# A change to a kernel

A Trainium2 kernel in raw Bass. Each change is traced through the code before it is run; then its result is given, and at the end why.

## The inputs

From the reference program:

~~~python
D_MODEL = 1024
BATCH = 1
SEQ = 1024
DEPTH = 1
N_MIXERS = 2
MLSTM_HEADS = 4
MLSTM_DK = 128
MLSTM_DV = D_MODEL // MLSTM_HEADS
MLSTM_CHUNK = 128
QK_WIDTH = MLSTM_HEADS * MLSTM_DK
V_WIDTH = MLSTM_HEADS * MLSTM_DV
N_GATE_COLS = 4 * MLSTM_HEADS
MLSTM_IN_WIDTH = 2 * QK_WIDTH + 2 * V_WIDTH + N_GATE_COLS
FORGET_BIAS = 3.0
POOL_WINDOWS = (2, 4, 8, 16)
POOL_GROUPS = len(POOL_WINDOWS)
POOL_GROUP_WIDTH = D_MODEL // POOL_GROUPS
D_FF = 4 * D_MODEL
PLE_DIM = 256
N_MLSTM_LAYERS = (DEPTH + N_MIXERS - 1) // N_MIXERS
N_POOL_LAYERS = DEPTH // N_MIXERS
EPS = 1e-6
RWKV_HEADS = 8
RWKV_HEAD_DIM = 64
RWKV_WIDTH = RWKV_HEADS * RWKV_HEAD_DIM
DECAY_LORA = 64
ICLR_LORA = 64
GN_EPS = 64e-5
ATT_HEADS = 8
ATT_HEAD_DIM = 64
ATT_WIDTH = ATT_HEADS * ATT_HEAD_DIM
KV_LATENT = 128
IDX_HEADS = 8
IDX_HEAD_DIM = 64
TOPK_MAX = 256
Q_BLOCK = 128
NUM_BUCKETS = 32
MAX_DISTANCE = 128
NORM_EPS = 1e-6
N_SHIFT = 3 * RWKV_WIDTH + DECAY_LORA + ICLR_LORA
N_IN = sum(COL_SIZES)
def setup_inputs(seed=0):
    out = dict(first_inputs(seed))
    for name, value in second_inputs(seed + 1).items():
        if name != "x":
            out[name + "_2"] = value
    return out
def setup_inputs(seed=0):
    import zlib
    import numpy as np
    out = dict(_drawn_inputs(seed))
    spreads = {}
    factors = {'norm_ple': 8.0,
     'ple_gate_b': 8.0,
     'ada_b_2': 5.023,
     'norm_g_2': 4.541,
     'w2_2': 5.173,
     'a0_2': 2.76,
     'k_k_2': 74.681,
     'k_a_2': 3.061,
     'lnx_g_2': 58.431,
     'lnx_b_2': 200.0,
     'kv_norm_g_2': 8.0,
     'w_uk_2': 4.048,
     'rel_bias_2': 23.42}
    for name, (base, spread) in spreads.items():
        noise = np.random.default_rng([zlib.crc32(name.encode()), seed]).standard_normal(out[name].shape)
        drawn = base * np.exp(spread * noise) if base else spread * noise
        out[name] = __import__('jax').numpy.asarray(drawn.astype(out[name].dtype))
    for name, factor in factors.items():
        out[name] = (out[name] * factor).astype(out[name].dtype)
    return out
~~~

## The kernel

This version passes the check below. Parts that the changes do not touch are left out, as marked.

~~~python
import numpy as np
import concourse.bass as bass
from concourse import mybir
from concourse.alu_op_type import AluOpType as ALU
F32 = mybir.dt.float32
F32R = mybir.dt.float32r
ACT = mybir.ActivationFunctionType
AX = mybir.AxisListType.X
P = 128
T = 1024
D = 1024
HALF = 512
# ... lines 13 to 20 left out
SLOTS = 4
# ... lines 22 to 110 left out
class Stream:
    def __init__(self, nc, m, name):
# ... lines 113 to 115 left out
        self.hi_ready = S(f"{name}_weights_hi")
        self.lo_ready = S(f"{name}_weights_lo")
# ... lines 118 to 120 left out
    def loads(self, sp, weights, units, others=None):
# ... lines 122 to 128 left out
        with sp.Fori(1, units // 2) as i:
            for s in range(2):
                sp.wait_ge(self.lo_ready, i * 2 + (s - 1))
                load(i * 2 + s, s)
        if units % 2:
            sp.wait_ge(self.lo_ready, units - 2)
            load(units - 1, 0)
    def hi(self, act, n, s):
        act.wait_ge(self.loaded[s], (n - s) * 8 + 16)
        act.wait_ge(self.products, n * 2)
        self.nc.scalar.copy(self.m.w_hi[:, s, :], self.m.w_raw[:, s, :]).then_inc(self.hi_ready, 1)
    def his(self, act, units):
        act.wait_ge(self.loaded[0], 16)
        self.nc.scalar.copy(self.m.w_hi[:, 0, :], self.m.w_raw[:, 0, :]).then_inc(self.hi_ready, 1)
# ... lines 143 to 147 left out
    def los(self, pool, units):
        m = self.m
        def lo(n, s):
            pool.wait_ge(self.hi_ready, n + 1)
            self.nc.gpsimd.tensor_tensor(m.w_lo[:, s, :], m.w_raw[:, s, :], m.w_hi[:, s, :].bitcast(F32),
                                         ALU.subtract).then_inc(self.lo_ready, 1)
# ... lines 154 to 167 left out
    def multiply(self, pe, units, hi, lo):
        def unit(n, s):
            pe.wait_ge(self.lo_ready, n + 1)
# ... lines 171 to 179 left out
    def drain(self, eng, hf, units, take, credit=2, per_unit=None):
# ... lines 181 to 190 left out
    st = Stream(nc, m, name)
# ... lines 192 to 218 left out
class Units:
    def __init__(self, nc, m, name, halves):
        S = new_semaphore(nc)
        self.nc, self.m, self.units = nc, m, len(halves)
        self.upto = [sum(halves[:n + 1]) for n in range(len(halves))]
        self.loaded = [S(f"{name}_loaded{q}") for q in range(SLOTS)]
        self.hi_ready, self.lo_ready = S(f"{name}_hi_ready"), S(f"{name}_lo_ready")
        self.products = S(f"{name}_half_products")
    def load(self, sp, n, weights):
        if n >= SLOTS:
            sp.wait_ge(self.products, self.upto[n - SLOTS])
        sp.dma_start(self.m.raw4[:, n % SLOTS, :], weights).then_inc(self.loaded[n % SLOTS], 16)
    def hi(self, act, n):
        act.wait_ge(self.loaded[n % SLOTS], 16 * (n // SLOTS + 1))
        self.nc.scalar.copy(self.m.hi4[:, n % SLOTS, :], self.m.raw4[:, n % SLOTS, :]).then_inc(self.hi_ready, 1)
    def lo(self, pool, n):
        pool.wait_ge(self.hi_ready, n + 1)
        self.nc.gpsimd.tensor_tensor(self.m.lo4[:, n % SLOTS, :], self.m.raw4[:, n % SLOTS, :],
                                     self.m.hi4[:, n % SLOTS, :].bitcast(F32), ALU.subtract).then_inc(self.lo_ready, 1)
    def tile_product(self, n, k, bank, hf, hi, lo):
        m, nc, s = self.m, self.nc, n % SLOTS
        w, out = slice(k * P, (k + 1) * P), m.ps[:, bank, :]
        nc.tensor.matmul(out, m.hi4[:, s, w], m.rounded(hi + k, half(hf)), start=(k == 0), stop=False)
        nc.tensor.matmul(out, m.hi4[:, s, w], m.rounded(lo + k, half(hf)), start=False, stop=False)
        return nc.tensor.matmul(out, m.lo4[:, s, w], m.rounded(hi + k, half(hf)), start=False, stop=(k == KT - 1))
    def half_product_at(self, pe, n, bank, hi_at, lo_at, ready=None):
        m, nc, s = self.m, self.nc, n % SLOTS
        out = m.ps[:, bank, :]
        pe.wait_ge(self.lo_ready, n + 1)
        for k in range(KT):
# ... lines 249 to 251 left out
            nc.tensor.matmul(out, m.hi4[:, s, w], hi_at(k), start=(k == 0), stop=False)
            nc.tensor.matmul(out, m.hi4[:, s, w], lo_at(k), start=False, stop=False)
            last = nc.tensor.matmul(out, m.lo4[:, s, w], hi_at(k), start=False, stop=(k == KT - 1))
        last.then_inc(self.products, 1)
    def half_product(self, pe, n, bank, hf, hi, lo, taken, before, ready=None):
        pe.wait_ge(self.lo_ready, n + 1)
# ... lines 258 to 286 left out
def mlstm_front(nc, m):
    S = new_semaphore(nc)
    earlier = len(IN_USE)
    st = Units(nc, m, "in", [2] * FRONT)
# ... lines 291 to 329 left out
    with nc.Block() as block:
        @block.sync
        def _(sp):
# ... lines 333 to 341 left out
            for n in range(2, FRONT):
# ... lines 343 to 349 left out
                elif n == 6:
# ... lines 351 to 356 left out
                elif n == 8:
# ... lines 358 to 365 left out
                elif n == 10:
# ... lines 367 to 373 left out
                elif n == 13:
                    sp.wait_ge(max_ready, 1)
                    sp.dma_start(m.d["scan_rows"][0], mx).then_inc(rows_stored, 16)
                elif n == 15:
# ... lines 378 to 387 left out
        def _(pe):
# ... lines 389 to 413 left out
            pe.wait_ge(st.lo_ready, 2)
# ... lines 415 to 519 left out
        def _(dve):
            step = Steps(dve, dstep)
            def rest_of_x(k):
                dve.wait_ge(x_hi, k + 1)
                dve.wait_ge(x_squared, k + 1)
                nc.vector.scalar_tensor_tensor(m.rounded(XR + k), m.chunk(XR + k), m.par("norm_mix", k),
                                               m.rounded(XF + k).bitcast(F32), ALU.mult, ALU.subtract).then_inc(x_lo, 1)
# ... lines 527 to 552 left out
            for n in range(1, FRONT):
# ... lines 554 to 563 left out
                if n == 3:
# ... lines 565 to 567 left out
                    step.done(nc.vector.scalar_tensor_tensor(lf, frow, 0.0, e1, ALU.min, ALU.subtract))
                    for rs, ts, _ in dirs:
                        step.done(nc.vector.tensor_tensor_scan(b[rs, ts], lf[rs, ts], zero[rs], 0.0, ALU.add, ALU.add))
                    step.done(nc.vector.tensor_tensor(g, irow, b, ALU.subtract))
# ... lines 572 to 603 left out
def mlstm_scan(nc, m):
    units = SCAN_UNITS
# ... lines 606 to 639 left out
    with nc.Block() as block:
        @block.sync
        def _(sp):
            for u in range(2, n_units + 2):
# ... lines 644 to 652 left out
                if n >= 0 and n % 2 == 0 and n < 2 * SLOTS:
# ... lines 654 to 816 left out
class Mlp:
# ... lines 818 to 828 left out
    def lo(self, f, i, o):
        return self.m.rounded(*quarter((OP_DOWN if f % 2 else OP_UP)[i], o))
# ... lines 831 to 834 left out
    def ring_hi(self, s):
        j = s % RING
        return self.m.hi4[:, j, 0:HALF] if j < SLOTS else self.m.rounded(RING_HIGH + j - SLOTS, half(0))
    def ring_lo(self, s):
        j = s % RING
        return self.m.hi4[:, j, HALF:2 * HALF] if j < SLOTS else self.m.rounded(RING_HIGH + j - SLOTS, half(1))
    def ring_raw(self, s):
        j = s % RING
        return self.m.wbuf[:, SLOTS + j, HALF:2 * HALF] if j < SLOTS else self.m.chunk(RING_HIGH + j - SLOTS, half(1))
    def a11(self, o):
        return self.m.raw4[:, o, 0:HALF]
    def a12(self, o):
        return self.m.raw4[:, o, HALF:2 * HALF]
# ... lines 848 to 886 left out
    hi, lo = {(0, 0): (B11, B21), (1, 0): (T2, OP_HI[0]), (1, 1): (T1, T3), (0, 1): (T4, B22)}[k // 4, hf]
# ... lines 888 to 891 left out
def rest_of_gate_input(nc, m, dve, k):
    dve.wait_ge(m.o_hi, k + 1)
    nc.vector.scalar_tensor_tensor(m.rounded(ORAW + k), m.chunk(ORAW + k), m.par("norm_mix", k),
                                   m.rounded(OX + k).bitcast(F32), ALU.mult, ALU.subtract).then_inc(m.o_lo, 1)
# ... lines 896 to 914 left out
def block_one_tail(nc, m):
    S = new_semaphore(nc)
    W0, P0, A0 = KT, 2 * KT, 4 * KT
    NA = 10
    st = m.tail
    J_W, J_P, J_A = 2 * W0, 2 * P0, 2 * P0 + 2 * KT
# ... lines 921 to 973 left out
    def source(n):
        if n < W0:
            return m.d["w_in"][FRONT + n]
        if n < P0:
            return m.d["w_out"][n - W0]
        if n < A0:
            return m.d["w_pgate"][(n - P0) % KT]
        return m.d["w_att"][ATT_ORDER[(n - A0) % NA]]
    with nc.Block() as block:
        @block.sync
        def _(sp):
# ... lines 985 to 993 left out
            def after_attention_unit(i):
# ... lines 995 to 1001 left out
                elif i == 2:
                    store_residual(0)
                elif i == 8:
                    sp.wait_ge(bias_copied, 1)
                    sp.dma_start(m.d["bias_rows"], brow).then_inc(bias_stored, 16)
                elif i == 10:
# ... lines 1008 to 1010 left out
                elif i == 12:
# ... lines 1012 to 1016 left out
                elif i == 11:
                    store_residual(1)
                elif i == 13:
                    sp.wait_ge(taken, J_A + NA + 2)
                    for q in range(2):
                        sp.dma_start(m.chunk(KD, rows=slice(64 * q, 64 * q + 64)), m.chunk(KW, rows=slice(0, 64))).then_inc(kd_loaded, 16)
            def load_top(f, o):
                if f == 0:
                    sp.wait_ge(st.products, st.upto[P0 - SLOTS + o])
# ... lines 1026 to 1029 left out
                sp.dma_start(m.raw4[:, o, :], m.d["w_mlp"][KT * f + o]).then_inc(mlp.top_loaded[o], 16)
# ... lines 1031 to 1078 left out
            for n in range(SLOTS, st.units):
                st.load(sp, n, source(n))
                if n == W0 + SLOTS - 1:
# ... lines 1082 to 1084 left out
                if n == P0 - 1:
                    feed_mlp()
                if n == P0 + SLOTS - 1:
# ... lines 1088 to 1092 left out
                after_attention_unit(n - SLOTS - A0)
# ... lines 1094 to 1097 left out
        def _(pe):
# ... lines 1099 to 1135 left out
            pe.wait_ge(st.lo_ready, 2)
# ... lines 1137 to 1146 left out
            for n in range(W0, P0):
                full(n, GH_T, GL_T, gated_ready if n == W0 else None)
            def wait_bank(f, i, o):
                t = taken_before(f)
                if f % 2 == 0:
# ... lines 1152 to 1156 left out
                    elif i == P2:
# ... lines 1158 to 1162 left out
                    elif i in (P5, P6):
                        pe.wait_ge(mlp.taken, t + o + 1)
                    elif i in (P7, P3):
# ... lines 1166 to 1168 left out
                else:
                    if i == P1:
                        pe.wait_ge(mlp.taken, t - PAIRS + o + 1)
                    elif i == P2:
# ... lines 1173 to 1176 left out
            def wait_operand(f, i, k):
                if is_split(f):
                    pe.wait_ge(mlp.op_lo, mlp.op_lo_0 + PAIRS * split_before(f, i) + k + 1)
                elif k == 0:
# ... lines 1181 to 1257 left out
            for i in range(2 * KT):
                hf, u = divmod(i, KT)
                n, j = P0 + i, J_P + i
# ... lines 1261 to 1269 left out
                elif i >= 6:
# ... lines 1271 to 1277 left out
            def absorbed(hf, h):
# ... lines 1279 to 1282 left out
                if h == 0:
                    pe.wait_ge(taken, J_A + NA * hf + 6)
# ... lines 1285 to 1288 left out
            def after_unit(i):
                hf, u = divmod(i, NA)
# ... lines 1291 to 1293 left out
                if u == 3:
                    pe.wait_ge(taken, J_A + NA * hf + 2)
# ... lines 1296 to 1300 left out
                if NA <= i < NA + 4:
                    for h in (2 * (i - NA), 2 * (i - NA) + 1):
                        absorbed(0, h)
                if i >= 2 * NA - 4:
                    for h in (2 * (i - 2 * NA + 4), 2 * (i - 2 * NA + 4) + 1):
                        absorbed(1, h)
            for i in range(2 * NA):
                hf, u = divmod(i, NA)
                n, j = A0 + i, J_A + i
# ... lines 1310 to 1315 left out
        def _(act):
# ... lines 1317 to 1325 left out
            def weights_hi(s):
# ... lines 1327 to 1329 left out
                elif s < SLOTS:
                    act.wait_ge(st.products, st.upto[P0 - SLOTS + s])
# ... lines 1332 to 1335 left out
                elif i == P4:
# ... lines 1337 to 1340 left out
            def operand_hi(t):
# ... lines 1342 to 1349 left out
                elif o == 0 and b:
# ... lines 1351 to 1356 left out
                elif i in (P1, P2, P3):
# ... lines 1358 to 1370 left out
            def keep_bank(f, i, o):
# ... lines 1372 to 1376 left out
                elif i == P5:
# ... lines 1378 to 1385 left out
            def second_input(e):
# ... lines 1387 to 1391 left out
                elif e < 8:
                    act.wait_ge(mlp.products, PER_PHASE * LAST + PAIRS * (P5 + 1))
                elif e >= 12:
                    act.wait_ge(mlp.products, PER_PHASE * LAST + PAIRS * (P6 + 1))
                nc.scalar.mul(m.rounded(*n2_place(k, hf)[0]), x, m.par("norm_ple", k)).then_inc(n2_hi, 1)
            def second_square(e):
# ... lines 1398 to 1400 left out
                elif e - 4 in (1, 2, 3):
                    act.wait_ge(x2_added, e - 4)
                elif e > 8:
# ... lines 1404 to 1441 left out
            for n in range(W0, P0):
                if n + 2 < P0:
                    st.hi(act, n + 2)
                else:
                    weights_hi(n + 2 - P0)
                for hf in range(2):
                    if n == P0 - 1 and hf:
# ... lines 1449 to 1459 left out
            for s in range(MP):
# ... lines 1461 to 1484 left out
                if s in (MP - 3, MP - 2):
                    st.hi(act, P0 + s - (MP - 3))
# ... lines 1487 to 1516 left out
            st.hi(act, P0 + 2)
            st.hi(act, P0 + 3)
# ... lines 1519 to 1522 left out
            for i in range(2 * KT):
                if i != 1:
                    st.hi(act, P0 + max(i + 3, 4))
# ... lines 1526 to 1537 left out
            for i in range(2 * NA):
                if A0 + i + 3 < st.units:
                    st.hi(act, A0 + i + 3)
# ... lines 1541 to 1547 left out
                hf, u = divmod(i, NA)
                if u == 1:
                    act.wait_ge(taken, J_A + NA * hf + 1)
                    act.wait_ge(s1_added, 2 * KT - 2)
                    nc.scalar.activation(ckv_r[hf], m.chunk(CKV, half(hf)), ACT.Square).then_inc(ckv_squared, 1)
                if u == 4:
                    root(ckv_r[hf], ckv_var, hf + 1, ckv_rooted)
                if i == 8:
                    act.wait_ge(bias_ready, 1)
                    nc.scalar.copy(brow, m.ps[0:AH, 5, 0:NDIST]).then_inc(bias_copied, 1)
                if NA <= i < NA + 4:
                    take_absorbed(0, 2 * (i - NA))
                if i >= 2 * NA - 4:
                    take_absorbed(1, 2 * (i - 2 * NA + 4))
        @block.gpsimd
        def _(pool):
            def add_square(j, before, squared, added):
                k, hf = divmod(j - before, 2)
                if k:
                    pool.wait_ge(squared, 2 * k + hf + 1)
                    nc.gpsimd.tensor_tensor(S1[hf], S1[hf], sq[hf], ALU.add).then_inc(added, 1)
            def weights_lo(s):
                f, i, o = where(s)
                if rest_by_pool(s):
                    pool.wait_ge(mlp.w_hi, mlp.w_hi_0 + s + 1)
                    nc.gpsimd.tensor_tensor(mlp.ring_lo(s), mlp.weights_raw(s), mlp.ring_hi(s).bitcast(F32), ALU.subtract
                                            ).then_inc(mlp.w_lo[1], 1)
            def add_second_square(e):
                k, hf = X2_ORDER[e]
                if e not in (0, 4):
                    pool.wait_ge(x2_squared, e + 1)
                    if e > 1:
                        pool.wait_ge(x2_added, e - 1 if e < 5 else e - 2)
                    nc.gpsimd.tensor_tensor(S1[hf], S1[hf], sq4[e % 4], ALU.add).then_inc(x2_added, 1)
            def rest_of_heads(f):
                for hf in range(2):
                    pool.wait_ge(g_hi, 2 * f + hf + 1)
                    nc.gpsimd.tensor_tensor(m.rounded(GL_T + f, half(hf)), m.chunk(GL_T + f, half(hf)),
                                            m.rounded(GH_T + f, half(hf)).bitcast(F32), ALU.subtract).then_inc(g_lo, 1)
            for n in range(W0):
                st.lo(pool, n + 2)
                for f in T_AFTER.get(n - 1, ()):
                    if f < LO_LAST:
                        rest_of_heads(f)
            for n in range(W0, P0):
                if n + 2 < P0:
                    st.lo(pool, n + 2)
                k = n - W0
                for hf in range(2):
                    if k >= 2:
                        pool.wait_ge(x_added, 2 * k + hf - 3)
                    add_square(2 * n + hf, J_W, x_squared, x_added)
            for s in range(MP):
                if s + HI_LEAD < MP:
                    weights_lo(s + HI_LEAD)
                if s >= 3:
                    f, i, o = where(s - 3)
                    if f == LAST and i in (P2, P7, P3, P4):
                        add_second_square(PAIRS * (P2, P7, P3, P4).index(i) + o)
                if s in (MP - 3, MP - 2):
                    st.lo(pool, P0 + s - (MP - 3))
            add_second_square(2 * KT - 3)
            add_second_square(2 * KT - 2)
            add_second_square(2 * KT - 1)
            def add_square_of_second_half(i):
                u = i - KT
                if u > 0:
                    pool.wait_ge(x3_squared, 2 * i + 1)
                    pool.wait_ge(s1_added, KT - 1 + u - 1)
                    nc.gpsimd.tensor_tensor(S1[1], S1[1], sq[0], ALU.add).then_inc(s1_added, 1)
            def add_gained(i):
                hf, u = divmod(i, KT)
                add_square_of_second_half(i)
                if u:
                    pool.wait_ge(x3_squared, 2 * i + 2)
                    if u > 1:
                        pool.wait_ge(s2_added, (KT - 1) * hf + u - 1)
                    nc.gpsimd.tensor_tensor(S2[hf], S2[hf], sq[1], ALU.add).then_inc(s2_added, 1)
            for i in range(2 * KT):
                if i == 2:
                    pool.wait_ge(p_hi, 2)
                    nc.gpsimd.tensor_tensor(m.rounded(PR, n=2), m.chunk(PR, n=2), m.rounded(PHI, n=2).bitcast(F32),
                                            ALU.subtract).then_inc(p_lo, 1)
# ... lines 1631 to 1647 stand in the diff
                k, hf = X2_REST_ORDER[r]
                hi, lo = n2_place(k, hf)
                dve.wait_ge(n2_hi, X2_ORDER.index((k, hf)) + 1)
                dve.wait_ge(mlp.products, PER_PHASE * LAST + PAIRS * ((P2, P7, P3, P4)[r // 4] + 1))
                nc.vector.scalar_tensor_tensor(m.rounded(*lo), m.chunk(TX + k, half(hf)), m.par("norm_ple", k),
                                               m.rounded(*hi).bitcast(F32), ALU.mult, ALU.subtract).then_inc(n2_lo, 1)
            def sum_inputs(k):
                def tile(c):
                    return m.chunk(*quarter(c, k % 4))
                dve.wait_ge(mlp.x_made, mlp.x_made_0 + 2 * k + 2)
                if k < 4:
                    nc.vector.tensor_tensor(tile(T1), tile(T3), tile(B11), ALU.subtract).then_inc(mlp.x_summed, 1)
                else:
                    dve.wait_ge(mlp.x_summed, k - 3)
                    nc.vector.tensor_tensor(tile(T3), tile(B22), tile(T3), ALU.subtract).then_inc(mlp.x_summed, 1)
                    nc.vector.tensor_tensor(tile(T2), tile(B22), tile(T1), ALU.subtract).then_inc(mlp.x_summed, 1)
                    dve.wait_ge(mlp.x_summed, 4 + 3 * (k - 4) + 2)
                    nc.vector.tensor_tensor(tile(T4), tile(B21), tile(T2), ALU.subtract).then_inc(mlp.x_summed, 1)
            def operand_lo(t):
                f, i, o = where(t)
                if not is_split(f):
                    return
                wait_operand_used(mlp, dve, f, i, o)
                dve.wait_ge(mlp.op_hi, mlp.op_hi_0 + PAIRS * split_before(f, i) + o + 1)
                nc.vector.tensor_tensor(mlp.lo(f, i, o), mlp.raw(f, i, o), mlp.hi(f, i, o).bitcast(F32), ALU.subtract
                                        ).then_inc(mlp.op_lo, 1)
            def weights_lo(s):
                f, i, o = where(s)
                if rest_by_pool(s):
                    return
                dve.wait_ge(mlp.w_hi, mlp.w_hi_0 + s + 1)
                if i == P5:
                    dve.wait_ge(mlp.summed, sums_made(f, P6, o))
                nc.vector.tensor_tensor(mlp.ring_lo(s), mlp.weights_raw(s), mlp.ring_hi(s).bitcast(F32), ALU.subtract
                                        ).then_inc(mlp.w_lo[0], 1)
            def sum_weights(s):
                f, i, o = where(s)
                if i in (P5, P7, P3):
                    dve.wait_ge(mlp.products, s - RING + 1)
                    dve.wait_ge(mlp.top_loaded[o], 16 * (f + 2))
                    dve.wait_ge(mlp.low_loaded[o], 16 * (f + 2))
                if i == P5:
                    nc.vector.tensor_tensor(mlp.ring_raw(s), mlp.a21(o), mlp.a22(o), ALU.add).then_inc(mlp.summed, 1)
                    dve.wait_ge(mlp.summed, sums_made(f, P5, o))
                    if f:
                        wait_weights_lo(mlp, dve, PER_PHASE * (f - 1) + PAIRS * P6 + o)
                    nc.vector.tensor_tensor(mlp.s2(o), mlp.ring_raw(s), mlp.a11(o), ALU.subtract).then_inc(mlp.summed, 1)
                elif i == P7:
                    nc.vector.tensor_tensor(mlp.ring_raw(s), mlp.a11(o), mlp.a21(o), ALU.subtract).then_inc(mlp.summed, 1)
                elif i == P3:
                    dve.wait_ge(mlp.summed, sums_made(f, P6, o))
                    nc.vector.tensor_tensor(mlp.ring_raw(s), mlp.a12(o), mlp.s2(o), ALU.subtract).then_inc(mlp.summed, 1)
            def root_inverse(hf):
                dve.wait_ge(rooted, hf + 1)
                nc.vector.reciprocal(R[hf], R[hf]).then_inc(inverse, 1)
            def first_relu(f, o):
                h = mlp.raw(1, P1, o)
                dve.wait_ge(inverse, 1)
                dve.wait_ge(mlp.taken, taken_before(f) + o + 1)
                nc.vector.scalar_tensor_tensor(h, h, 0.0, R[0], ALU.max, ALU.mult).then_inc(mlp.relu, 1)
            def take_hidden(s):
                f, i, o = where(s)
                t, g = taken_before(f), f // 2
                dve.wait_ge(mlp.products, s + 1)
                if i == P2:
                    h = mlp.raw(1, P1, o)
                    dve.wait_ge(mlp.copied, mlp.copied_0 + copies_made(f, P1, o))
                    nc.vector.tensor_tensor(h, mlp.bank2(o), h, ALU.add).then_inc(mlp.taken, 1)
                    if f:
                        first_relu(f, o)
                elif i == P7:
                    h = mlp.c22(o)
                    dve.wait_ge(mlp.copied, mlp.copied_0 + copies_made(f, P5, o))
                    nc.vector.tensor_tensor(h, mlp.bank1(o), h, ALU.add).then_inc(mlp.taken, 1)
                    dve.wait_ge(inverse, 2)
                    dve.wait_ge(mlp.taken, t + PAIRS + o + 1)
                    nc.vector.scalar_tensor_tensor(h, h, 0.0, R[1], ALU.max, ALU.mult).then_inc(mlp.relu, 1)
                elif i == P3:
                    h = mlp.c12(o)
                    dve.wait_ge(mlp.copied, mlp.copied_0 + copies_made(f, P6, o))
# ... lines 1728 to 1730 left out
                elif i == P4:
# ... lines 1732 to 1741 left out
            def sum_hidden(f, o):
# ... lines 1743 to 1748 left out
                nc.vector.tensor_tensor(t1, mlp.c12(o), b11, ALU.subtract).then_inc(mlp.h_summed, 1)
                dve.wait_ge(mlp.h_summed, mlp.h_summed_0 + a + 2 * o + 1)
                nc.vector.tensor_tensor(t2, mlp.c22(o), t1, ALU.subtract).then_inc(mlp.h_summed, 1)
            def sum_hidden_last(f, o):
# ... lines 1753 to 1757 left out
                nc.vector.tensor_tensor(mlp.raw(1, P4, o), mlp.raw(1, P2, o), mlp.raw(1, P6, o), ALU.subtract).then_inc(mlp.h_summed, 1)
            def sum_hidden_third(f, o):
                if f == 0 and o == 0:
                    dve.wait_ge(mlp.stored[P7], 32)
                nc.vector.tensor_tensor(mlp.raw(1, P7, o), mlp.c22(o), mlp.c12(o), ALU.subtract).then_inc(mlp.h_summed, 1)
# ... lines 1763 to 1770 left out
            def rest_of_last_heads(f):
                for hf in range(2):
                    dve.wait_ge(g_hi, 2 * f + hf + 1)
                    nc.vector.tensor_tensor(m.rounded(GL_T + f, half(hf)), m.chunk(GL_T + f, half(hf)),
                                            m.rounded(GH_T + f, half(hf)).bitcast(F32), ALU.subtract).then_inc(g_lo_last, 1)
# ... lines 1776 to 1815 left out
            for n in range(W0, P0):
                k = n - W0
                for hf in range(2):
# ... lines 1819 to 1824 left out
                    if n == P0 - 1 and hf == 0:
# ... lines 1826 to 1832 left out
                if n == P0 - 2:
# ... lines 1834 to 1886 left out
                if f == LAST and i == P3 and o:
                    rest_of_second_input(4 + o - 1)
                if f == LAST and i == P4 and o == 0:
                    rest_of_second_input(7)
                if f == LAST and i == P4 and o >= 2:
                    rest_of_second_input(8 + o - 2)
            take_output(MP - 1)
            for r in range(10, 2 * KT):
                rest_of_second_input(r)
            dve.wait_ge(summed, 3)
            nc.vector.tensor_scalar(token_stat, m.ps[:, 6, 0:8], 1.0 / D, EPS, ALU.mult, ALU.add).then_inc(variance, 1)
            dve.wait_ge(rooted, 3)
            nc.vector.reciprocal(token_stat, token_stat).then_inc(inverse, 1)
            for hf in range(2):
                dve.wait_ge(spread, hf + 1)
                nc.vector.tensor_copy(R[hf], m.ps[:, 7 - hf, :]).then_inc(spread_copied, 1)
            def scale_gate(i):
                hf, u = divmod(i, KT)
                j = J_P + i
                dve.wait_ge(st.products, j + 1)
                if i >= 3:
                    dve.wait_ge(x3_ready, i - 2)
                if i == 0:
                    dve.wait_ge(spread_copied, 2)
                nc.vector.tensor_tensor(work[i % 3], m.ps[:, j % 4, :], R[hf], ALU.mult).then_inc(taken, 1)
            def add_gated(i):
                hf, u = divmod(i, KT)
                x = m.chunk(TX + u, half(hf))
                dve.wait_ge(sigmoid_ready, i + 1)
                dve.wait_ge(pe_products, i + 1)
                nc.vector.tensor_tensor(work[i % 3], work[i % 3], m.ps[:, 4 + i % 2, :], ALU.mult).then_inc(pe_taken, 1)
                dve.wait_ge(pe_taken, i + 1)
                nc.vector.tensor_tensor(x, x, work[i % 3], ALU.add).then_inc(x3_ready, 1)
            def add_square(u):
                if u:
                    dve.wait_ge(x3_squared, 2 * u + 1)
                    if u > 1:
                        dve.wait_ge(s1_added, u - 1)
                    nc.vector.tensor_tensor(S1[0], S1[0], sq[0], ALU.add).then_inc(s1_added, 1)
            def join_variance(hf):
                v2, v1 = join_stat[hf][:, 0:4], join_stat[hf][:, 4:8]
                dve.wait_ge(j_summed, hf + 1)
                nc.vector.tensor_scalar(v2, m.ps[:, 6, 0:4], 1.0 / D, None, ALU.mult).then_inc(mod_steps, 1)
                nc.vector.tensor_scalar(v1, m.ps[:, 6, 4:8], 1.0 / D, EPS, ALU.mult, ALU.add).then_inc(mod_steps, 1)
                dve.wait_ge(mod_steps, 7 + 2 * hf)
                nc.vector.scalar_tensor_tensor(v2, v1, EPS, v2, ALU.mult, ALU.add).then_inc(j_var, 1)
            def join_inverse(hf):
                dve.wait_ge(j_rooted, hf + 1)
                nc.vector.reciprocal(join_stat[hf], join_stat[hf]).then_inc(j_inverse, 1)
            def joined(hf, k):
                if k == 0:
                    dve.wait_ge(j_copied, 2 * hf + 1)
                nc.vector.scalar_tensor_tensor(m.chunk(AL_T + k, half(hf)), m.chunk(TX + k, half(hf)), g_join[:, k:k + 1],
                                               S2[hf], ALU.mult, ALU.mult).then_inc(y_ready, 1)
            def rest_of_joined(hf, k):
                dve.wait_ge(h_hi, hf * KT + k + 1)
                y = m.chunk(AL_T + k, half(hf))
                nc.vector.scalar_tensor_tensor(m.rounded(AL_T + k, half(hf)), y, m.mod[:, k:k + 1],
                                               m.rounded(AH_T + k, half(hf)).bitcast(F32), ALU.add, ALU.subtract).then_inc(h_lo, 1)
            def residual(hf, k):
                x = m.chunk(TX + k, half(hf))
                if k == 0:
                    dve.wait_ge(j_copied, 2 * hf + 2)
                nc.vector.scalar_tensor_tensor(x, x, m.par("norm_final", k), S1[hf], ALU.mult, ALU.mult).then_inc(res_ready, 1)
            def latent_steps(hf, u):
                if u == 3:
                    dve.wait_ge(ckv_summed, hf + 1)
                    nc.vector.tensor_scalar(ckv_r[hf], m.ps[:, 4, :], 1.0 / P, EPS, ALU.mult, ALU.add).then_inc(ckv_var, 1)
                if u == 4:
                    dve.wait_ge(ckv_rooted, hf + 1)
                    nc.vector.reciprocal(ckv_r[hf], ckv_r[hf]).then_inc(ckv_inverse, 1)
                    dve.wait_ge(ckv_inverse, hf + 1)
                    nc.vector.scalar_tensor_tensor(m.chunk(LT, half(hf)), m.chunk(CKV, half(hf)), m.par("kv_norm", 0),
                                                   ckv_r[hf], ALU.mult, ALU.mult).then_inc(lat_ready, 1)
                if u == 5:
                    dve.wait_ge(wi_turned, hf + 1)
                    nc.vector.tensor_copy(m.wi[:, 4 * hf:4 * hf + 4, :],
                                          m.ps[:, 5, :].rearrange("p (a b) -> p a b", a=4)[:, :, 64:64 + AH]).then_inc(wi_copied, 1)
            def take_absorbed(hf, h):
                q = KT * hf + h
# ... lines 1967 to 1974 stand in the diff
                    dve.wait_ge(p_hi, 1)
                    nc.vector.tensor_tensor(m.rounded(PW, n=2), m.chunk(PW, n=2), m.rounded(PWH, n=2).bitcast(F32),
                                            ALU.subtract).then_inc(p_lo, 1)
                if i >= 2:
                    add_gated(i - 2)
                    if i - 2 < KT:
                        add_square(i - 2)
                if i == KT + 2:
                    join_variance(0)
                if i >= KT + 4:
                    for k in range(2 * (i - KT - 4), 2 * (i - KT - 3)):
                        joined(0, k)
                    for k in range(2 * (i - KT - 4), 2 * (i - KT - 3)):
                        rest_of_joined(0, k)
            for i in (2 * KT - 2, 2 * KT - 1):
                add_gated(i)
            for i in range(2 * NA):
                hf, u = divmod(i, NA)
# ... lines 1993 to 1998 stand in the diff
                    join_inverse(1)
                if i in (5, 6, 7):
                    for k in range(3 * (i - 5), min(KT, 3 * (i - 4))):
                        joined(1, k)
                    for k in range(3 * (i - 5), min(KT, 3 * (i - 4))):
                        rest_of_joined(1, k)
                if i < 2:
                    for k in range(4 * i, 4 * i + 4):
                        residual(0, k)
                if i in (8, 9):
                    for k in range(4 * i - 32, 4 * i - 28):
                        residual(1, k)
                latent_steps(hf, u)
                if NA <= i < NA + 4:
                    take_absorbed(0, 2 * (i - NA) + 1)
                if i >= 2 * NA - 4:
                    take_absorbed(1, 2 * (i - 2 * NA + 4) + 1)
    for sem in m.scan_only:
        IN_USE.remove(sem)
        nc.release_semaphore(sem)
def score_rows(m, b):
    n = P * (b + 1)
    if b == T // P - 1:
        return m.chunk(SCORE_LAST)
    at = sum(P * (c + 1) for c in range(2, b))
    return m.flat(SCORES, 4)[:, at:at + n]
def make_select_stream(nc, m):
    retire_semaphores(m)
    m.hn = Units(nc, m, "hn", [2] * HN_UNITS)
PERIOD = 16
OTHERS = list(range(13, HN_UNITS))
HN_ORDER = [12] + [n for p in range(RP) for n in [4 + p, p, 8 + p] + OTHERS[5 * p:5 * p + 5]] + OTHERS[5 * RP:]
HN_FUNCS = [ACT.Identity] * 13 + [ACT.Silu] * 8 + [ACT.Sigmoid] * 16
DECAY = float(np.exp(-0.5))
NORM_FLOOR = 1e-24
PK, PR_, PKK, PA, PW_, PC = 28, 29, 30, 31, 33, 36
INVERT_AT, BONUS_AT, MARK_AFTER = [21, 77, 121, 158], [41, 92, 133, 169], [13, 21, 33, 45, 59]
def group_at(j, first):
    p, rest = divmod(j - 3 - first, PERIOD)
    return p if rest == 0 and 0 <= p < RP else None
def select_and_project(nc, m):
    S = new_semaphore(nc)
    st = m.hn
    idx_ready, relu_done, relu_used, masked = S("idx_ready"), S("relu_done"), S("relu_used"), S("idx_masked")
    relus = ([m.tflat[:, q * T:(q + 1) * T] for q in range(4)] + [m.chunk(KW), m.xtra[:, 0:T]]
             + [m.wflat[:, (2 * SLOTS - 2 + q) * 1024:(2 * SLOTS - 1 + q) * 1024] for q in range(2)])
    NR = len(relus)
    index_units = [(b, h) for b in range(2, T // P) for h in range(AH)]
    NI = len(index_units)
    topk_step, marked, selected, taken = S("topk_step"), S("rows_marked"), S("selected"), S("hn_bank_taken")
    stored = [S(f"hn_stored{u}") for u in range(2)]
    consts_ready, mixed_raw, shifted, tanh_done, lora_loaded = S("mix_consts"), S("mix_parts"), S("shifted"), S("lora_tanh"), S("lora_loaded")
    kk_raw, squared, summed, clamped, rooted = S("kk_raw"), S("kk_squared"), S("kk_summed"), S("kk_clamped"), S("kk_rooted")
    inverse, kk_ready, factor_ready, neg_ready = S("kk_inverse"), S("kk_ready"), S("key_factor"), S("decay_negated")
    lora_products, lora_taken = S("lora_products"), S("lora_taken")
    k_ready, b_ready, cum_ready, before_ready = S("k_ready"), S("b_ready"), S("cum_ready"), S("cum_before_ready")
    keep_ready = S("keep_ready")
    rr_ready, bonus_in, bonus_summed, bonus_out = S("rr_ready"), S("bonus_ready"), S("bonus_summed"), S("bonus_weighted")
    e1_ready, e2_ready, e3_ready = S("decay_before"), S("decay"), S("decay_inverse")
    ra_ready, r_ready, ends_ready, rk_ready, rb_ready = S("ra_ready"), S("r_ready"), S("decay_ends"), S("rk_ready"), S("rb_ready")
    v_stored, ra_stored, bonus_stored, r_stored, rk_stored, rb_stored = [
        S(x + "_stored") for x in ("v", "ra", "bonus", "r", "rk", "rb")]
    top8 = m.gcols[:, 0, 0:8]
    ROUNDS = TOPK // 8
    HALVES = 2 * HN_UNITS
    K, R, KK, A, W, C = [m.chunk(c) for c in (PK, PR_, PKK, PA, PW_, PC)]
    X, LO, V = m.tflat[:, 2048:3072], m.tflat[:, 3072:4096], m.tflat[:, 1024:2048]
    S1 = m.xtra[:, 0:T + 1]
    lora_w = m.xtra[:, T + 32:T + 32 + 2 * P]
    LONG = 14 * RL
    keep = m.flat(SCORES, 4)[:, 25 * P:25 * P + LONG]
    rest_mu, rest_ka = m.decay_b[:, 0:13], m.decay_b[:, 16:16 + RP]
    floor, above = m.decay_b[:, 20:21], m.decay_b[:, 21:22]
    mixes = [n for n in range(HN_UNITS) if HN_ORDER[n] < 13]
    plain = [n for n in range(HN_UNITS) if HN_ORDER[n] >= 13]
    def mixed(unit):
        n = HN_ORDER.index(unit)
        return mixes.index(n) + 1, [R, K, V, LO][unit // 4]
    def key_mix(p):
        return 3 * p + 2
    with nc.Block() as block:
        @block.sync
        def _(sp):
# ... lines 2082 to 2085 left out
            for n in range(SLOTS):
# ... lines 2087 to 2091 left out
            for j in range(HALVES):
                n = j // 2 + SLOTS
# ... lines 2094 to 2121 left out
        def _(pool):
# ... lines 2123 to 2129 left out
            for j in range(HALVES):
# ... lines 2131 to 2144 left out
                if p is not None:
                    pool.wait_ge(cum_ready, 2 * (p + 1))
                    nc.gpsimd.tensor_tensor(W, C, W, ALU.subtract).then_inc(before_ready, 1)
# ... lines 2148 to 2393 left out
    units = [(b, h) for b in range(NB) for h in range(AH)]
# ... lines 2395 to 2571 left out
def rwkv_scan(nc, m):
# ... lines 2573 to 2590 left out
    st = t[:, 2560:2816].rearrange("p (a v) -> p a v", a=RP)
# ... lines 2592 to 2634 left out
    with nc.Block() as block:
# ... lines 2636 to 2829 left out
        def _(pool):
# ... lines 2831 to 2835 left out
            for i in range(NPAIR):
# ... lines 2837 to 2854 left out
                else:
                    pool.wait_ge(attn_hi, k + 1)
                    nc.gpsimd.tensor_tensor(m.rounded(YB + k), m.chunk(YB + k), m.rounded(YB_HI + k).bitcast(F32), ALU.subtract
# ... lines 2858 to 2990 left out
def finish_outputs(nc, m, out):
    S = new_semaphore(nc)
    st = m.finish
# ... lines 2994 to 3012 left out
    def pair_product(pe, j, n, out_chunk, hf, hi, lo, ready=None, tiles=range(4)):
        s, nn = n % SLOTS, out_chunk % 2
        if 0 in tiles:
            pe.wait_ge(st.lo_ready, n + 1)
# ... lines 3017 to 3020 left out
        for k in tiles:
# ... lines 3022 to 3025 left out
            nc.tensor.matmul(o, m.hi4[:, s, w], m.rounded(hi + k, half(hf)), start=(k == 0), stop=False)
            nc.tensor.matmul(o, m.hi4[:, s, w], m.rounded(lo + k, half(hf)), start=False, stop=False)
            last = nc.tensor.matmul(o, m.lo4[:, s, w], m.rounded(hi + k, half(hf)), start=False, stop=(k == 3))
        if 3 in tiles:
            last.then_inc(st.products, 1)
    with nc.Block() as block:
        @block.sync
        def _(sp):
# ... lines 3034 to 3043 left out
            for n in range(SLOTS, 2 * PASS):
# ... lines 3045 to 3056 left out
        def _(pe):
# ... lines 3058 to 3086 left out
            for i in range(2 * KT):
                hf, u = divmod(i, KT)
                n, j = 2 * PASS + i, JO + i
                pe.wait_ge(st.lo_ready, n + 1)
                pe.wait_ge(taken, j - 3 if i >= 4 else j - 7)
                for k in range(KT):
                    if i == 0 or i == KT:
                        pe.wait_ge(m_lo, 2 * k + hf + 1)
                    w, o, s = slice(k * P, (k + 1) * P), m.ps[:, j % 4, :], n % SLOTS
                    hi, lo = MERGED_HI[k], GB_AT[k]
                    nc.tensor.matmul(o, m.hi4[:, s, w], m.rounded(hi, half(hf)), start=(k == 0), stop=False)
                    nc.tensor.matmul(o, m.hi4[:, s, w], m.rounded(lo, half(hf)), start=False, stop=False)
                    last = nc.tensor.matmul(o, m.lo4[:, s, w], m.rounded(hi, half(hf)), start=False, stop=(k == KT - 1))
# ... lines 3100 to 3213 left out
        def _(dve):
# ... lines 3215 to 3219 left out
            def rest_of_rwkv(n):
                p, hf = unit[n]
                dve.wait_ge(y_hi, n + 1)
                nc.vector.tensor_tensor(m.rounded(RC + p, half(hf)), rwkv(p, hf), m.rounded(F_HI + p, half(hf)).bitcast(F32),
                                        ALU.subtract).then_inc(y_lo, 1)
            def rest_of_merged(c):
                for hf in range(2):
                    dve.wait_ge(m_hi, 2 * c + hf + 1)
                    g = m.chunk(GB_AT[c], half(hf))
                    nc.vector.tensor_tensor(m.rounded(GB_AT[c], half(hf)), g, m.rounded(MERGED_HI[c], half(hf)).bitcast(F32),
                                            ALU.subtract).then_inc(m_lo, 1)
# ... lines 3231 to 3304 left out
def build(nc, stop=None):
# ... lines 3306 to 3318 left out
    m.wbuf = sb("wbuf", [P, 2 * SLOTS, 1024])
    regions = [sb(f"region{q}", [P, 8, T]) for q in range(5)]
    regions_r = [rounded(f"region{q}_rounded", [P, 8, T], at + 4 * (2 * SLOTS + 8 * q) * 1024) for q in range(5)]
    m.w_hi = rounded("weights_hi", [P, 2, 1024], at + 4 * 2048)
    m.w_lo = rounded("weights_lo", [P, 2, 1024], at + 4 * 4096)
    m.lo4 = rounded("weights_lo_in_place", [P, SLOTS, 1024], at)
    m.hi4 = rounded("weights_hi_by_slot", [P, SLOTS, 1024], at + 4 * SLOTS * 1024)
# ... lines 3326 to 3345 left out
    m.raw4 = m.wbuf[:, 0:SLOTS, :]
# ... lines 3347 to 3351 left out
    m.values = nc.alloc_sbuf_tensor_at("values_by_head", [P, NC, MH, DV + 1], F32, offset=at + 4 * (2 * SLOTS + VT) * 1024)
# ... lines 3353 to 3435 left out
~~~

## The check

Each version is built for the chip and then run in the instruction-level simulator with its race detector on. The run must end, and the outputs must be finite and agree with the reference within bounds. A version can fail by a data race, a semaphore race, a deadlock, NaN or inf, wrong values, a read of memory that it has not written, or a refusal by the build. The simulator fills memory that was never written with NaN and refuses most reads of bytes that still belong to an earlier tile.

## Change 1, to the kernel above

~~~diff
--- before.py
+++ after.py
@@ -1631,17 +1631,10 @@
                 if i == 0:
                     st.lo(pool, P0 + 2)
                     st.lo(pool, P0 + 3)
-                elif i == 1:
-                    st.lo(pool, P0 + 4)
-                else:
-                    st.lo(pool, P0 + i + 3)
                 if i >= 2:
                     add_gained(i - 2)
             add_gained(2 * KT - 2)
             add_gained(2 * KT - 1)
-            for i in range(2 * NA):
-                if A0 + i + 3 < st.units:
-                    st.lo(pool, A0 + i + 3)
         @block.vector
         def _(dve):
             def rest_of_second_input(r):
@@ -1967,8 +1960,16 @@
                 dve.wait_ge(res_stored, 16 * KT * (hf + 1))
                 dve.wait_ge(qabs_products, q + 1)
                 nc.vector.tensor_scalar(m.chunk(QABS + h, half(hf)), m.ps[:, 7, :], 0.125, None, ALU.mult).then_inc(qabs_emptied[1], 1)
+            def unit_lo(n):
+                dve.wait_ge(st.hi_ready, n + 1)
+                nc.vector.tensor_tensor(m.lo4[:, n % SLOTS, :], m.raw4[:, n % SLOTS, :], m.hi4[:, n % SLOTS, :].bitcast(F32),
+                                        ALU.subtract).then_inc(st.lo_ready, 1)
             for i in range(2 * KT):
                 scale_gate(i)
+                if i == 1:
+                    dve.wait_ge(st.lo_ready, P0 + SLOTS)
+                if i:
+                    unit_lo(P0 + i + 3)
                 if i == KT + 3:
                     join_inverse(0)
                 if i == 0:
@@ -1993,6 +1994,8 @@
                 j = J_A + i
                 dve.wait_ge(st.products, j + 1)
                 nc.vector.tensor_copy(m.chunk(QA + ATT_ORDER[u], half(hf)), m.ps[:, j % 4, :]).then_inc(taken, 1)
+                if A0 + i + 3 < st.units:
+                    unit_lo(A0 + i + 3)
                 if i == 2:
                     join_variance(1)
                 if i == 3:
~~~

### Trace

1. The diff, in order.
 - Pool, gate loop: `st.lo(pool, P0 + 4)` and `st.lo(pool, P0 + i + 3)` are removed. `P0 + 2` and `P0 + 3` stay at `i == 0`.
 - Pool, attention loop: the loop of `st.lo(pool, A0 + i + 3)` is removed.
 - DVE: new `unit_lo(n)`, which waits `st.hi_ready`, reads `raw4` and `hi4`, writes `lo4` and increments `st.lo_ready`.
 - DVE, gate loop: at `i == 1` it waits `st.lo_ready >= P0 + SLOTS`, then for `i >= 1` calls `unit_lo(P0 + i + 3)`.
 - DVE, attention loop: `unit_lo(A0 + i + 3)` after the bank copy.

2. Coverage of units. With KT = 8: W0 = 8, P0 = 16, A0 = 32, NA = 10. The attention loop has 20 units, so `st.units` is 52, if the hidden list follows A0 + 2*NA. The pool keeps units 0 to 19. DVE at `i = 1` makes unit 20, at `i = 2` unit 21, at `i = 15` unit 34. Attention `i = 0` makes 35, `i = 10` makes 45, `i = 16` makes 51, and `i = 17` would be 52 and is guarded off. Every unit from 20 to 51 is made exactly once and in order.

3. Can two engines' increments meet one wait on `lo_ready` in different ways? The pool's last increment, for unit 19, brings the count to 20. DVE's guard is `dve.wait_ge(st.lo_ready, P0 + SLOTS)`, also 20, which cannot pass before all pool increments. DVE's own increment for unit 20 makes 21, and PE waits n + 1 = 21 for that unit. Waits of 17 to 20 can be met only by the pool. The two engines' increments are strictly ordered, and later ones come from one in-order queue. The guard closes this question.

4. Operands. `lo4` is placed at `at`, the address of `wbuf`, and `raw4` is `wbuf[:, 0:SLOTS, :]`; thus the subtraction is in place with identical addresses. `hi4` sits SLOTS*1024 floats further. Both inputs and the output start at partition 0, so the Trainium skill's hazard for two SBUF inputs starting in different quadrants does not arise. It gives `tensor_tensor` no 2-port mode, so there is no split-half order that could upset an in-place write. All shapes are [128, 1024], float32 inputs with a rounded output, the form `rest_of_merged` already uses on DVE.

5. Is the data ordered for unit 20, slot 0? `load` waits `products >= upto[16]` and then DMAs. ACT `hi` waits `loaded[0]`, copies, and increments `hi_ready` to 21. `unit_lo(20)` waits 21, so the DMA and the ACT copy both precede it. PE waits `lo_ready >= 21` before reading. The next overwrite of slot 0 is load 24, behind the products of unit 20, which are behind DVE's completion. ACT's next write to `hi4` slot 0 follows that load. At unit 51, slot 3, the same chain holds, with previous user 47.

6. Does ACT issue the highs in the needed order? Before the loop it issues 18 and 19. `st.hi(act, P0 + max(i + 3, 4))` gives 20 at `i = 0`, nothing at `i = 1`, 21 at `i = 2`, and 34 at `i = 15`. In the attention loop it gives 35 at `i = 0` and 51 at `i = 16`. `hi_ready >= n + 1` therefore always means high n.

7. Can the blocking wait on DVE close a cycle? For gate `i = 1`, DVE has passed products of unit 17 and waits for lows 18 and 19. The pool reaches these after `add_second_square`, with highs issued by ACT before its loop. None printed needs DVE beyond `i = 1`. Then `unit_lo(20)` needs ACT's first high in its loop and load 20, which needs only the products of unit 16.
 For `i = 2`, `unit_lo(21)` needs ACT to finish its iteration 1 before `add_gated(0)` has run. Would ACT's iteration 1 need `x3_ready`? The ACT lines are left out. The printed consumers, `add_square(i - 2)` and `add_gained(i - 2)`, follow in iteration `i`, after `add_gated(i - 2)`, consistent with a lag of two. `scale_gate` precedes `unit_lo`, so a sigmoid of the same index is fed. No printed line shows a cycle.

8. A middle trip, `i = 11` (KT + 3). DVE runs `unit_lo(30)` and then `join_inverse(0)`, which waits `j_rooted`. `join_variance(0)` was issued at `i = 10`, so ACT's root is fed before this point. From `i = 12`, `joined` writes and `rest_of_joined` waits `h_hi`, both after `unit_lo`, whose high is the first instruction of ACT's iteration. That does not reverse the order. Load 30 needs the product of unit 26, while DVE has already seen 27.

9. PE side. Unit n needs the low that DVE makes three iterations back. Up to its `unit_lo`, DVE at iteration i waits on PE only for the product of unit i, so PE can already run units i + 1 and i + 2. `add_gated(i - 3)` in the preceding iteration needs `pe_products >= i - 2`; its PE issue point is left out, but that index is far behind the unit at which PE could stall.

10. Attention loop against the sync queue. After load 44 the queue waits `bias_copied`, from ACT's `i == 8`; load 45 is needed by DVE only at `i = 10`. After load 47 it runs `store_residual(1)`, whose residuals DVE writes at `i = 8, 9`; load 48 is needed at `i = 13`. After load 49, `taken >= J_A + NA + 2` = 60 is reached at DVE `i = 11`; load 50 is needed at `i = 15`. For `i == 12` the lines are hidden, but the next load, 49, is needed only at `i = 14`. The latent steps also fit: variance at u = 3, root on ACT at u = 4 after that iteration's high, reciprocal on DVE at u = 4 after `unit_lo`.

11. `take_absorbed`. DVE at `i = 10` makes low 45 and then waits for absorbed products issued by PE after unit 42. Lows 43 and 44 are already made. At `i = 16` PE needs `taken >= 64`, reached by the copy at DVE `i = 15`. No cycle appears.

12. What went with the removed pool lines? Only waits on `hi_ready`. `add_gained` keeps `x3_squared`, `s1_added` and `s2_added`; the subtraction of `PR` keeps `p_hi >= 2`, and its two inputs are ACT's high and the loaded raw. At `i = 2` that subtraction may now issue earlier, no longer behind low 20. `p_lo` already had two incrementers, DVE and pool; the removed `hi_ready` wait never passed through DVE's `p_lo` instruction by any printed line, so it ordered nothing between them.

13. Weighing. The riskiest new access is DVE's in-place write of `lo4` together with its share of `lo_ready`. The `hi_ready` wait closes the first and the wait for 20 closes the second. The remaining risk is a cycle through the hidden ACT iteration lines, for which the printed lags leave room. The forecast is a pass.

Verdict before the run: it passes the check (chance of passing: 85 in 100).

### Result

The version passed the check. It also gave the right result on a Trainium2 chip.

## Why change 1 passed

A near version failed with a semaphore race:

~~~text
SemaphoreRace: DVE (I-13449) increments semaphore 105:tail_lo_ready from 20 to 21 and is not ordered after PE (I-7783)'s wait for it >= 20, which can be met by Pool (I-10800) (incremented it to 20) and also by this update: on hardware the wait may pass after either.
~~~

From that version to this one:

~~~diff
--- before.py
+++ after.py
@@ -1967,4 +1967,6 @@
             for i in range(2 * KT):
                 scale_gate(i)
+                if i == 1:
+                    dve.wait_ge(st.lo_ready, P0 + SLOTS)
                 if i:
                     unit_lo(P0 + i + 3)
~~~

The place most easily broken is the handover of `st.lo_ready` from Pool to DVE. Pool still makes the lows of units 18 and 19, which raise the count to 19 and 20; DVE makes unit 20 onward. The line that keeps this right is `dve.wait_ge(st.lo_ready, P0 + SLOTS)`, a wait for 16 + 4 = 20.

Without it, `unit_lo(20)` waits only for `hi_ready` 21, which follows ACT's copies and not Pool's subtractions. `scale_gate(1)` has seen only unit 17's product. Nothing then orders Pool's last increment before DVE's first, so an early DVE increment could let PE's wait for 20, unit 19's, pass before Pool has written that low. The near version's message says this: DVE's update from 20 to 21 "is not ordered after PE (I-7783)'s wait for it >= 20", which Pool (I-10800) can also meet. The only differing lines are the guard.

With the guard, the count is already 20 before DVE adds anything, and all later increments come from one engine's queue. The data chain holds too: `hi_ready` orders DMA and ACT before the in-place subtraction, and the next load of the slot waits for PE's products. The rule about increments comes from the message. The version passed in the simulator and, separately, gave the right result on the chip.

The trace in hindsight. Step 3 decided it: it asked whether two engines' increments could meet one wait and closed it with the guard for 20, the very line whose absence gives the near version's race. Steps 7 and 9 rested on left-out ACT and PE lines, step 10 on hidden sync lines at `i == 12` (it leaves out `i == 10`, hidden as well), step 11 on the hidden place of `after_unit`, and step 2 on the hidden length of `st.units`. The pass settles the doubt about a cycle through those lines for this version.

To carry over. When the increments of one counting semaphore move from one engine to another midway, check that the new engine's first increment is ordered after the old engine's last one, as by a wait for its final count, or after the waits that the old engine's increments meet; a wait on a shared upstream producer does not order the two.
